# A change to a kernel

A Trainium2 kernel in raw Bass. Each change is traced through the code before it is run; then its result is given, and at the end why.

## The inputs

From the reference program:

~~~python
D_MODEL = 1024
BATCH = 1
SEQ = 512
DEPTH = 2
GRID_W = 64
CTX_LEN = 256
HEAD_DIM = 64
ROPE_THETA = 10000.0
Q_BLOCK = 128
MLA_HEADS = 8
MLA_Q_RANK = 256
MLA_KV_RANK = 128
MLA_NOPE = 64
MLA_ROPE = 32
MLA_V = 64
SWA_HEADS = 8
SWA_KV_HEADS = 2
SWA_GROUP = SWA_HEADS // SWA_KV_HEADS
WINDOW = 128
DIFF_HEADS = D_MODEL // (2 * HEAD_DIM)
D_FF = 2816
ALPHA = (2 * DEPTH) ** 0.25
BETA = (8 * DEPTH) ** -0.25
LN_EPS = 1e-5
RMS_EPS = 1e-6
NEG_INF = -1e30
N_EVEN = (DEPTH + 1) // 2
N_ODD = DEPTH // 2
EVEN_Q_SIZES = (MLA_Q_RANK, SWA_HEADS * HEAD_DIM)
EVEN_KV_SIZES = (MLA_KV_RANK, MLA_ROPE, SWA_KV_HEADS * HEAD_DIM, SWA_KV_HEADS * HEAD_DIM)
EVEN_Q_COLS = sum(EVEN_Q_SIZES)
EVEN_IN = EVEN_Q_COLS + sum(EVEN_KV_SIZES)
EVEN_OUT = MLA_HEADS * MLA_V + SWA_HEADS * HEAD_DIM
DIFF_QK_COLS = DIFF_HEADS * 2 * HEAD_DIM
ODD_IN = 3 * DIFF_QK_COLS
ODD_OUT = DIFF_HEADS * 2 * HEAD_DIM
DEPTH_2 = 1
SSM_WIDTH = D_MODEL // 2
SSM_GROUP = 16
SSM_STATE = 64
DT_MIN = 1e-3
def setup_inputs(seed=0):
    out = dict(first_inputs(seed))
    for name, value in second_inputs(seed + 1).items():
        if name != "x":
            out[name + "_2"] = value
    return out
def setup_inputs(seed=0):
    import zlib
    import numpy as np
    out = dict(_drawn_inputs(seed))
    spreads = {}
    factors = {'b_mod': 7.227,
     'ln1_g': 2.992,
     'ln1_b': 2.835,
     'ln2_g': 3.077,
     'ffn_conv_b': 8.0,
     'mla_q_norm': 8.0,
     'mla_w_qb': 5.814,
     'mla_kv_norm': 8.0,
     'swa_sink': 31.842,
     'diff_lam_q1': 8.0,
     'diff_lam_k1': 5.751,
     'diff_lam_q2': 38.0,
     'diff_lam_k2': 64.0,
     'diff_subln_g': 64.0,
     'mix_norm_g_2': 2.919,
     'ssm_lam_re_2': 200.0,
     'q_norm_g_2': 29.467,
     'k_norm_g_2': 30.691,
     'cmp_pe_2': 12.269,
     'ffn_norm_g_2': 13.573,
     'ln2_b': 4.091,
     'ssm_lam_im_2': 42.776,
     'ssm_b_re_2': 57.928,
     'ssm_b_im_2': 57.464,
     'ssm_c_re_2': 57.408,
     'ssm_c_im_2': 57.296,
     'ssm_log_dt_2': 44.368}
    for name, (base, spread) in spreads.items():
        noise = np.random.default_rng([zlib.crc32(name.encode()), seed]).standard_normal(out[name].shape)
        drawn = base * np.exp(spread * noise) if base else spread * noise
        out[name] = jnp.asarray(drawn.astype(out[name].dtype))
    for name, factor in factors.items():
        out[name] = (out[name] * factor).astype(out[name].dtype)
    return out
~~~

## The kernel

This version passes the check below. Parts that the changes do not touch are left out, as marked.

~~~python
import math
from contextlib import ExitStack
import numpy as np
import concourse.bass as bass
from concourse import mybir
F32 = mybir.dt.float32
F32R = mybir.dt.float32r
I32 = mybir.dt.int32
ALU = mybir.AluOpType
ACT = mybir.ActivationFunctionType
AX_X = mybir.AxisListType.X
P = 128
D = 1024
KD = D // P
S, L = 512, 256
T = S + L
# ... lines 17 to 19 left out
HD = 64
MLA_H, NOPE, ROPE = 8, 64, 32
MLA_D = NOPE + ROPE
SWA_H, KV_H = 8, 2
DIFF_H = 8
# ... lines 25 to 32 left out
NSA_H = 8
# ... lines 34 to 37 left out
HALF = 12
# ... lines 39 to 48 left out
    for half, ms in halves():
# ... lines 50 to 58 left out
def mod1_chunks(half, m, down=False):
    if down:
        step = HALF - 1 + m if half == 0 else None
    else:
        step = m - 1 if half == 0 else m - 1 + KD
    steps_ = MF - 1 + KD
# ... lines 65 to 75 stand in the diff
EARLY = 2 * KD
def mod_steps():
    steps, given = [], {0: EARLY, 1: 0}
    def step(where, layer, n):
# ... lines 80 to 86 left out
    for half, ms in halves():
# ... lines 88 to 100 left out
    for key in IN2:
# ... lines 102 to 116 left out
CONSTS = [("ident", 128), ("rot64", 128), ("rot32", 32), ("cos64", S), ("sin64", S),
# ... lines 118 to 120 left out
    at, out = 0, {}
# ... lines 122 to 126 left out
C_AT, C_N = columns(CONSTS)
def build(nc, io, known):
# ... lines 129 to 134 left out
    with ExitStack() as ctx:
        def sb(name, shape, dt=F32):
            return ctx.enter_context(nc.sbuf_tensor(name, shape, dt))
        X = sb("X", [P, KD, T])
# ... lines 139 to 142 left out
        Y = sb("Y", [P, Y_N])
# ... lines 144 to 147 left out
        C = sb("C", [P, C_N])
        PR = sb("PR", [P, P_N])
        MOD = sb("MOD", [P, 2, 48, 2])
        silu_c = sb("silu_c", [P, KD, 32])
        stat = sb("stat", [P, 128])
        MT = sb("MT", [P, 2, 2 * P])
        DECAY = sb("DECAY", [P, SSM_T])
        eps = sb("eps", [P, 3])
        LNC = sb("LNC", [P, 32])
        PSA = ctx.enter_context(nc.psum_tensor("PSA", [P, PS_RING, 1024], F32))
        PSF = PSA[:].rearrange("p a b -> p (a b)")
        PS = [PSA[:, i, :] for i in range(PS_RING)] + [PSF[:, 3584:4096], PSF[:, 3072:3584],
                                                       PSF[:, 512:1024], PSF[:, 1536:2048],
                                                       PSF[:, 2560:3072]]
        PAIR_T = PSF[:, 2048:3584]
        def const(name, rows=slice(0, P)):
            a, n = C_AT[name]
            return C[rows, a:a + n]
        def par(name, lo=0, n=None, rows=slice(0, P)):
            a, m = P_AT[name]
            return PR[rows, a + lo:a + lo + (m - lo if n is None else n)]
        def sem(name):
            return ctx.enter_context(nc.semaphore(name))
# ... lines 171 to 197 left out
        gate_begun = sem("gate_begun")
# ... lines 199 to 204 stand in the diff
        kcmp_squared = sem("kcmp_squared")
# ... lines 206 to 215 left out
        params_landed = sem("params_landed")
# ... lines 217 to 223 stand in the diff
        row_max = sem("row_max")
# ... lines 225 to 234 left out
        psum_filled = [sem(f"psum_filled{i}") for i in range(len(PS))]
        psum_drained = [sem(f"psum_drained{i}") for i in range(len(PS))]
        weights_landed = [sem(f"weights_landed{i}") for i in range(W_RING)]
        steps = {"act_step": 0, "dve_step": 0, "pool_step": 0, "rounded": 0, "split": 0}
        given = {}
        def one(name, key=None):
            given[name] = given.get(name, 0) + 1
            known[name, key] = given[name]
            return 1
        def value(name, key=None):
            return known.get((name, key), 1)
        def take(key, at=None):
            if at is None:
                given["jobs"] = given.get("jobs", -1) + 1
                at = given["jobs"] % PS_RING
            given["slot", at] = given.get(("slot", at), 0) + 1
            known["job", key] = (at, given["slot", at])
        def slot(key):
            return known.get(("job", key), (0, 1))[0]
        def turn(key):
            return known.get(("job", key), (0, 1))[1]
# ... lines 256 to 281 left out
        def part(buf, at, *dims):
            n = int(np.prod(dims))
            v = buf[:, at:at + n]
            if len(dims) == 1:
                return v
            names = "abcd"[:len(dims)]
            return v.rearrange(f"p ({' '.join(names)}) -> p {' '.join(names)}",
                               **dict(zip(names, dims)))
# ... lines 290 to 313 left out
        MEANS = {T: part(Y, 16896, P), S: HTMP[:, 0, S:S + P]}
        ROOTS = {T: part(Y, 17024, P), S: HTMP[:, 0, S + P:T]}
        ROOTS2, MIX_SUM = HTMP[:, 1, S:S + P], HTMP[:, 1, S + P:T]
        SQUARES = {"ln1_0": (part(Y, 10240, KD, S), part(Y, 8192, KD, L)),
# ... lines 318 to 322 left out
        for m, at, rest in ((4, 0, 7680), (5, 2048, 8192), (6, 4096, 8704), (7, 10240, 17664)):
# ... lines 324 to 330 left out
        for chunk, buf, at in ((("up", 0, 1), YS, 12288), (("gate", 0, 2), YS, 14336),
                               (("diff_in", 3), YS, 10240), (("diff_in", 4), YS, 12288),
                               (("up", 1, 1), HS, 8192), (("gate", 1, 2), HS, 10240),
                               (("in2", "u", 3), YS, 0), (("in2", "cb", 0), YS, 2048),
                               (("up", 2, 1), YS, 16384), (("gate", 2, 2), YS, 12288)):
            HOMES[chunk] = part(buf, at, 2, CHUNK)
        LN_SCALE, LN_SHIFT = (LNC[:, a:a + 16].rearrange("p (k s) -> p k s", s=2) for a in (0, 16))
# ... lines 338 to 346 left out
        GC = part(Y, 24 * T, 3, T)
# ... lines 348 to 355 stand in the diff
        CB = part(Y, 6144, 4, S)
        EC = (part(Y, 5120, 2, S), part(Y, 11264, 2, S))
        XB = (part(Y, 2048, 2, S), part(Y, 3072, 2, S))
        VB, ZB = part(Y, 18432, 2, S), part(Y, 19456, 2, S)
# ... lines 360 to 367 stand in the diff
        ETMP = part(C, spare + S, S)
        EA = MT[:].rearrange("p a b -> p (a b)").rearrange("p (c i a) -> p c i a", c=2, i=SSM_T)
        EB = silu_c[:].rearrange("p a b -> p (a b)").rearrange("p (c i a) -> p c i a", c=2, i=SSM_T)
        HID = part(Y, 15872, 2, P)
# ... lines 372 to 377 left out
        BP = {3: BB, 2: part(H32, 8192, 2, SSM_T, 32), 1: part(H32, 9216, 2, SSM_T, 32)}
# ... lines 379 to 382 left out
        NP = [part(Y, at, 1024) for at in (8192, 9216, 10240, 14848)]
        NPT = (part(Y, 11264, 1024), part(Y, 13824, 1024))
        PC = part(Y, 12288, 4, 8, 16)
        PCT = part(Y, 12800, S)
        VC = part(Y, 13312, 8, HD)
# ... lines 388 to 421 left out
        PASSES = {key: range(0 if key == "ln1_0" else 4, KD)
# ... lines 423 to 474 left out
        def nsa_width(u):
            return (u[2] + 1) * P
# ... lines 477 to 494 left out
        def _(sp):
# ... lines 496 to 507 left out
            for c in range(3, len(wplan)):
                if c == W_RING:
                    sp.dma_start(C[:], io["consts"]).then_inc(consts_landed, 16)
# ... lines 511 to 522 left out
        def _(pe):
            def mm(out, lhsT, rhs, first, last):
                return pe.matmul(out, lhsT, rhs, start=first, stop=last)
# ... lines 526 to 1076 left out
            pe.wait_ge(psum_drained[3], given["slot", 3])
# ... lines 1078 to 1113 left out
            def chunk_inputs(q):
                keys = [("bu", q, h) for h in range(2)]
# ... lines 1116 to 1121 left out
                for ri in range(2):
                    for j in range(STEP):
                        for r in range(4):
                            key, rows = keys[r // 2], slice(32 * r, 32 * r + 32)
# ... lines 1126 to 1130 left out
            def lag_kernels():
# ... lines 1132 to 1136 left out
                for later in range(2):
                    if later:
                        pe.wait_ge(observed, value("observed", 2))
                    for q in range(4):
                        for ri in range(2):
                            for r in range(4):
                                i, rows = 4 * q + r, slice(32 * r, 32 * r + 32)
# ... lines 1144 to 1168 left out
                ins.then_inc(psum_filled[slot(key)], 1)
            HIDDEN_AT = ((4, 6), (7, 8))
# ... lines 1171 to 1179 stand in the diff
                        take(key, at)
                        if turn(key) > 1:
                            pe.wait_ge(psum_drained[slot(key)], turn(key) - 1)
                chunk = ("cmp1", which, part_)
                pe.wait_ge(weights_landed[w_slot(*chunk)], w_turn(*chunk))
                w = W[:, w_slot(*chunk), :].rearrange("p (j c) -> p j c", c=256)
                for m, key in enumerate(keys):
                    for j in range(4):
                        ins = mm(PS[slot(key)][:, 0:32], w[:, j, m * P:(m + 1) * P], XKV[:, which, 4 * part_ + j, :],
                                 part_ == j == 0, part_ == j == 3)
                    if part_ == 3:
                        ins.then_inc(psum_filled[slot(key)], 1)
                if part_ < 3:
# ... lines 1193 to 1206 stand in the diff
                for m in range(2):
                    pe.wait_ge(psum_drained[slot(("hidden", 0, m))], turn(("hidden", 0, m)))
                project(("kcmp",), lambda k: wk[:, k, :], 2, lambda k, lo, n: HK[:, k, :], ((0, 32, 0),), at=7)
            def compressed_values():
                wv = W[:, w_slot("cmp2"), 256:384].rearrange("p (k c) -> p k c", k=2)
                for m in range(2):
                    pe.wait_ge(psum_drained[slot(("hidden", 1, m))], turn(("hidden", 1, m)))
                project(("vcmp",), lambda k: HID[:, k, :], 2, lambda k, lo, n: wv[:, k, :], ((0, HD, 0),), at=8)
                w_last_job(("vcmp",), "cmp2")
# ... lines 1216 to 1231 stand in the diff
            def compressed_turned():
                key = ("cmp_turned",)
                pe.wait_ge(cmp_weights, value("cmp_weights"))
                take(key, 5)
# ... lines 1236 to 1242 left out
            def values_and_gates(between):
# ... lines 1244 to 1250 left out
                for c in range(3):
# ... lines 1252 to 1266 left out
                    else:
# ... lines 1268 to 1278 stand in the diff
                if n == 3:
# ... lines 1280 to 1312 stand in the diff
                take(key, 2)
# ... lines 1314 to 1322 left out
            def nsa_output(u, n):
# ... lines 1324 to 1329 left out
                outs = [PS[slot(key)][HD * t:HD * t + HD, i * P:(i + 1) * P] for t in range(2)]
                if b == 0:
                    for t in range(2):
                        mm(outs[t], VC[:, 2 * p + t, :], PCT[:, i * P:(i + 1) * P], True, False)
                pe.wait_ge(psum_drained[slot((u, "turned"))], turn((u, "turned")))
# ... lines 1335 to 1345 stand in the diff
                if n == 1:
# ... lines 1347 to 1375 left out
        def _(act):
            def link(ins):
                n = steps["act_step"] = steps["act_step"] + 1
                ins.then_inc(act_step, 1)
                act.wait_ge(act_step, n)
            def copy_out(key, dst, rows=slice(0, P), lo=0, n=T, scale=1.0, func=ACT.Copy):
# ... lines 1382 to 1391 stand in the diff
                act.wait_ge(weights_landed[c % W_RING], 16 * (c // W_RING + 1))
# ... lines 1393 to 1404 left out
            def round_input(key, k, src, dst):
                act.wait_ge(input_made, value("input_made", (key, k)))
                act.activation(dst, src, ACT.Copy).then_inc(input_rounded, one("input_rounded", (key, k)))
            def norm_of(key):
# ... lines 1409 to 1411 left out
                def square_of(r, k):
                    lo, n, _ = ranges[r]
                    if pre:
                        tile_ = made_by(key, r, k)
                        act.wait_ge(psum_drained[slot(tile_)], turn(tile_))
                    elif k == KD - 1:
                        at = 5 if r else 4
                        act.wait_ge(psum_drained[at], turn((key, "spread", "mean", r)))
                    else:
                        act.wait_ge(centred, value("centred", (key, r, k)))
                    act.activation(SQUARES[key][r][:, k, :], X[:, k, lo:lo + n], ACT.Square)\
                        .then_inc(squared, one("squared", (key, r, k)))
# ... lines 1424 to 1428 left out
                def root_of(r):
                    q = ranges[r][1] // 4
                    act.wait_ge(psum_filled[5], turn((key, "var", r)))
                    act.activation(ROOTS[n_all][:, 0:q], PS[5][:, 256 * r:256 * r + q], ACT.Sqrt,
                                   bias=eps[:, 1:2] if pre else eps[:, 0:1]).then_inc(psum_drained[5], 1)
                    if mix:
                        act.wait_ge(mix_sums, value("mix_sums", r))
                        act.activation(ROOTS2[:, 0:q], MIX_SUM[:, 0:q], ACT.Sqrt, bias=eps[:, 2:3])\
                            .then_inc(mix_rooted, one("mix_rooted", r))
                def spread_inverse(r):
                    act.wait_ge(psum_drained[5 if r else 4], turn((key, "spread", "inverse", r)))
                def scale_and_round(r, k):
                    lo, n, s = ranges[r]
                    if k < KD and not pre:
# ... lines 1443 to 1446 left out
                        if mix:
                            act.activation(X[:, k, lo:lo + n], X[:, k, lo:lo + n], ACT.Identity,
                                           scale=par("ln2_g", 8 + k, 1), bias=par("ln2_b", 8 + k, 1))\
# ... lines 1450 to 1540 left out
            def feed_forward(f, n):
                for half, ms in halves():
# ... lines 1543 to 1546 left out
                    for m in ms:
# ... lines 1548 to 1570 left out
                        if f == 1 and m == 5:
                            act.wait_ge(angles, value("angles"))
                            act.activation(SM[:, 10, :], SM[:, 9, :], ACT.Sin)
                            act.activation(SM[:, 11, :], SM[:, 9, :], ACT.Sin, scale=0.5).then_inc(sines, one("sines"))
# ... lines 1575 to 1648 left out
            for g in range(2):
                for c in range(3):
                    more_weights(("diff_in", 16 + 4 * g + c))
                if g:
                    act.wait_ge(lambda_logs, value("lambda_logs"))
                    act.activation(stat[:, 34:36], stat[:, 32:34], ACT.Exp).then_inc(lambda_exps, one("lambda_exps"))
# ... lines 1655 to 1701 left out
            def in2(key):
# ... lines 1703 to 1707 left out
                elif what == "cc":
                    if m >= 2:
                        act.wait_ge(psum_drained[slot(("cx", m - 2))], turn(("cx", m - 2)))
                    copy_out(key, ZT[:, m % 2, :], n=S)
                elif what == "q2":
                    if m == 0:
# ... lines 1714 to 1720 stand in the diff
                ps = PS[slot(("lags",))][:, 0:S].rearrange("p (b k c) -> p k b c", b=2, c=32)
                later = X[:, :, S:T].rearrange("p k (b c) -> p k b c", c=P)
                for r in range(4):
                    rows = slice(32 * r, 32 * r + 32)
# ... lines 1725 to 1735 left out
            def hidden_keys():
                for m in range(2):
                    copy_out(("hidden", 0, m), HK[:, m, :], n=32, func=ACT.Gelu_apprx_tanh)
            def hidden_values():
                for m in range(2):
# ... lines 1741 to 1760 stand in the diff
                act.activation(KCS[:, 0:32], ps[:, 0:32], ACT.Square).then_inc(kcmp_squared, one("kcmp_squared"))
# ... lines 1762 to 1790 stand in the diff
            values_and_gates()
            for n in range(len(NSA_UNITS) + 5):
                if n == 2:
                    copy_out(("cmp_turned",), PCT, n=S)
# ... lines 1795 to 1835 left out
        def _(pool):
            def link(ins):
                n = steps["pool_step"] = steps["pool_step"] + 1
                ins.then_inc(pool_step, 1)
                pool.wait_ge(pool_step, n)
# ... lines 1841 to 1856 left out
            pool.memset(eps[:, 1:2], RMS_EPS).then_inc(constants_set, one("constants_set"))
# ... lines 1858 to 1861 left out
            pool.tensor_copy(KM[64:96, :, :], KR[64:96, :].unsqueeze(1).broadcast_to((32, MLA_H, T))).then_inc(shared_key_spread, one("shared_key_spread"))
# ... lines 1863 to 1885 left out
        def _(dve):
            def link(ins):
                n = steps["dve_step"] = steps["dve_step"] + 1
                ins.then_inc(dve_step, 1)
                dve.wait_ge(dve_step, n)
            tt, ts, stt = dve.tensor_tensor, dve.tensor_scalar, dve.scalar_tensor_tensor
            def early_sums(q):
                key = ("early", q, "sums")
                dve.wait_ge(psum_filled[slot(key)], turn(key))
                tt(MOD[:, 0, 0:16, :].rearrange("p (h c) s -> p h c s", h=2)[:, :, 2 * q:2 * q + 2, :],
                   PS[slot(key)][:, 0:8].rearrange("p (h c s) -> p h c s", h=2, c=2),
                   par("b_mod", 0, 16).rearrange("p (h c) -> p h c", h=2)[:, :, 2 * q:2 * q + 2].unsqueeze(3)
                   .broadcast_to((P, 2, 2, 2)), ALU.add).then_inc(psum_drained[slot(key)], 1)
# ... lines 1899 to 2352 left out
            for n in range(11):
# ... lines 2354 to 2371 left out
                if n == 9:
                    dve.wait_ge(psum_drained[slot(("kva_ms",))], turn(("kva_ms",)))
                    link(dve.reciprocal(RST[:, 1, :], RST[:, 1, :]))
                    stt(KVA, KVA, par("kv_norm"), RST[:, 1, :], ALU.mult, ALU.mult).then_inc(low_rank_normed, one("low_rank_normed", 1))
# ... lines 2376 to 2405 left out
            for n in range(len(units) + 6):
# ... lines 2407 to 2424 left out
                if 1 <= n <= len(units):
# ... lines 2426 to 2428 left out
                    _, s0, s1, inverse, ratio = diff_stat(n - 1)
# ... lines 2430 to 2432 left out
                    stt(p0, p1, ratio, p0, ALU.mult, ALU.add).then_inc(rows_normalised, one("rows_normalised", u))
            dve.wait_ge(head_rooted, value("head_rooted"))
            dve.reciprocal(stat[:, 96:128], stat[:, 96:128]).then_inc(head_inverted, one("head_inverted"))
# ... lines 2436 to 2455 left out
            dve.tensor_reduce(eps[:, 2:3], LN_SCALE[:, :, 1], AX_X, ALU.add)                .then_inc(mix_sums, one("mix_sums", "constant"))
            feed_forward(1, LAT)
            norm_of("ln2_1", lambda m, s: MOD[:, 1, 40 + m, s:s + 1])
            def in2(key):
# ... lines 2460 to 2465 left out
                elif what in ("kc", "vc"):
                    which = {"kc": 0, "vc": 1}[what]
                    dve.wait_ge(psum_filled[slot(key)], turn(key))
# ... lines 2469 to 2477 stand in the diff
                    dve.wait_ge(psum_drained[slot(key)], turn(key))
                    z = CX[:, m, :]
                    link(ts(CV, z, par("conv2", 8 + m, 1), None, ALU.mult))
                    link(stt(CV[:, 1:S], z[:, 0:S - 1], par("conv2", 4 + m, 1), CV[:, 1:S], ALU.mult, ALU.add))
# ... lines 2482 to 2487 left out
            def chunk_states(q):
# ... lines 2489 to 2505 left out
                for t in range(4):
                    i, cols = 4 * q + t, slice(t * CHUNKS, (t + 1) * CHUNKS)
# ... lines 2508 to 2545 left out
                dve.wait_ge(observed, value("observed", j))
# ... lines 2547 to 2565 stand in the diff
                for q in range(4):
# ... lines 2567 to 2600 stand in the diff
            mx = stat[:, 64:96]
            link(dve.tensor_reduce(mx, rows_, AX_X, ALU.max))
            link(ts(mx, mx, NEG / 10, None, ALU.max))
            tt(rows_, rows_, mx.unsqueeze(2).broadcast_to((P, 32, 16)), ALU.subtract).then_inc(cmp_shifted, one("cmp_shifted"))
            dve.wait_ge(cmp_exped, value("cmp_exped"))
# ... lines 2606 to 2612 stand in the diff
            m4 = mx.rearrange("p (i h) -> p i h", i=4)
            link(tt(m4, m4, g0, ALU.mult))
            tt(rows_, rows_, mx.unsqueeze(2).broadcast_to((P, 32, 16)), ALU.mult).then_inc(cmp_weights, one("cmp_weights"))
            for n in range(len(NSA_UNITS) + 6):
                if n in (6, 8, 10):
                    more_weights(("in2", "vg", (n - 6) // 2))
                if n < len(NSA_UNITS):
# ... lines 2620 to 2622 left out
                    both = PS[slot(key)].rearrange("p (t c) -> p t c", t=2)
# ... lines 2624 to 2627 left out
                if 2 <= n < len(NSA_UNITS) + 2:
# ... lines 2629 to 2631 left out
                    _, sums, inverse = nsa_stat(n - 2)
# ... lines 2633 to 2636 left out
                    for t in range(2):
                        rows = NP[(n - 2) % 4][:, t * S:t * S + w]
# ... lines 2639 to 2691 left out
def tiles(a):
    return a.reshape(-1, P, a.shape[-1]).transpose(1, 0, 2)
def column(v):
    return v.reshape(-1, P).T
# ... lines 2696 to 2701 stand in the diff
            return cols(i["w_mod"][key[1]], P * key[2])
# ... lines 2703 to 2721 left out
        if what in ("mix0", "mix1", "mix2", "diff_in"):
            name = {"mix0": "ab_w_out", "mix1": "diff_w_out", "mix2": "w_out_2", "diff_in": "diff_w_in"}[what]
            return cols(i[name][0], P * key[1])
        if what in ("gate", "up"):
# ... lines 2726 to 2729 left out
        if what == "down":
# ... lines 2731 to 2733 left out
            return cols(w[first:min(first + D, (HALF * P, D_FF)[half])], P * m)
        if what == "in2":
            w, name = i["w_in_2"][0], key[1]
# ... lines 2737 to 2746 stand in the diff
            return tiles(i["cmp_w1_2"][0, key[1], 512 * key[2]:512 * key[2] + 512])
        if what == "cmp2":
            wk, wv = tiles(i["cmp_w2_2"][0, 0]), tiles(i["cmp_w2_2"][0, 1])
            return np.concatenate([np.concatenate([wk, wk], 2).reshape(P, -1), wv.reshape(P, -1)], 1)
        if what == "mg":
            return cols(i["w_in_2"][0], 3352 + D * key[2] + P * key[1])
        if what == "glu":
# ... lines 2754 to 2760 stand in the diff
    for n, key in enumerate(plan):
# ... lines 2762 to 2764 left out
def pack_params(i):
    def states(v):
        return v.reshape(SSM_T, P).T
    def rows(v, n=1):
        return np.broadcast_to(v.reshape(1, -1), (P, v.size))
    cols = {
# ... lines 2771 to 2785 left out
        "kn": np.tile(i["k_norm_g_2"][0].T, (2, 1)),
# ... lines 2787 to 2790 left out
        cols[n] = np.concatenate([column(i[n][0]), column(i[n][1])], 1)
# ... lines 2792 to 2831 left out
    return np.concatenate([c[n] for n, _ in CONSTS], 1).astype(np.float32), rope32.reshape(P, -1)
# ... lines 2833 to 2846 left out
    for _ in range(2):
# ... lines 2848 to 2855 left out
~~~

## The check

Each version is built for the chip and then run in the instruction-level simulator with its race detector on. The run must end, and the outputs must be finite and agree with the reference within bounds. A version can fail by a data race, a semaphore race, a deadlock, NaN or inf, wrong values, a read of memory that it has not written, or a refusal by the build. The simulator fills memory that was never written with NaN and refuses most reads of bytes that still belong to an earlier tile.

## Change 1, to the kernel above

~~~diff
--- before.py
+++ after.py
@@ -65,11 +65,13 @@
     return range(0) if step is None or step < 0 else range(48 * step // steps_, 48 * (step + 1) // steps_)
 IN2 = ([("u", m) for m in range(4)] + [("cb", m) for m in range(4)]
        + [(w, m) for m in range(4) for w in ("cc", "cx")]
-       + [(w, g) for w in ("kc", "vc") for g in range(KV_H)] + [("q2", m) for m in range(4)]
-       + [(w, g) for g in range(KV_H) for w in ("ksel", "kwin")]
+       + [("kc", 0), ("vc", 0)] + [("q2", m) for m in (2, 3, 0, 1)] + [("ksel", 0), ("kwin", 0)]
        + [("vg", c) for c in range(3)])
-CMP_AT = [(key, ("cmp1", n // 4, n % 4)) for n, key in enumerate(IN2[18:26])] + [(("kwin", 0), ("cmp2",))]
-QK_JOBS = IN2[20:28]
+IN2_TILES = IN2[4:24]
+HIDDEN_STEP = 14
+CMP_AT = [(IN2_TILES[HIDDEN_STEP + n // 2], ("cmp1", n // 4, n % 4)) for n in range(8)] + [(("ksel", 0), ("cmp2",))]
+QK_JOBS = IN2[18:24]
+HEAD_OF = [p + 4 * t for p in range(4) for t in range(2)]
 STEP = 4
 CHUNKS = S // STEP
 TURNED_AT = {14: (3, 2), 15: (1,), 17: (0,)}
@@ -199,6 +201,8 @@
         gate_ready = sem("gate_ready")
         head_rooted = sem("head_rooted")
         head_inverted = sem("head_inverted")
+        head_inverse_ready = sem("head_inverse_ready")
+        head_columns_set = sem("head_columns_set")
         head_squared = sem("head_squared")
         input_ready = sem("input_ready")
         kcmp_normed = sem("kcmp_normed")
@@ -217,7 +221,6 @@
         phasor_parts = sem("phasor_parts")
         phasors = sem("phasors")
         pool_step = sem("pool_step")
-        qk_normed = sem("qk_normed")
         qk_squared = sem("qk_squared")
         residual_scaled = sem("residual_scaled")
         rope_done = sem("rope_done")
@@ -348,8 +351,8 @@
         U = part(H32, 8192, 4, S)
         CX = part(H32, 8192 + 2048, 4, S)
         QN = part(Y, 0, 4, S)
-        KSL = part(Y, 2048, KV_H, S)
-        KWN = part(Y, 3072, KV_H, S)
+        KSL = part(Y, 2048, S)
+        KWN = part(Y, 3072, S)
         VSL = part(Y, 4096, 4, P)
         VWN = part(Y, 4608, 4, P)
         XKV = part(Y, 5120, 2, 16, 32)
@@ -360,8 +363,9 @@
         CV = VB[:, 0, :]
         OB = part(Y, 8192, STEP - 1, 2, SSM_T, 32)
         OBJ = [OB[:, j] for j in range(STEP - 1)] + [part(Y, 0, 2, SSM_T, 32)]
-        QSQ = part(Y, 8192, 2, S)
-        QR = part(Y, 9216, 2, S)
+        QSQ = part(Y, 8192, 4, S)
+        HEAD_ROOTS = part(Y, 10240, 2, P)
+        PICK = part(Y, 20480, 64)
         ZT = part(Y, 4096, 2, S)
         spare = C_AT["cos64"][0]
         SM = part(C, spare, 32, SSM_T)
@@ -1171,9 +1175,8 @@
             def hidden(which, part_):
                 keys = [("hidden", which, m) for m in range(2)]
                 if part_ == 0:
-                    for g in range(2):
-                        key = (("kc", "vc")[which], g)
-                        pe.wait_ge(psum_drained[slot(key)], turn(key))
+                    key = (("kc", "vc")[which], 0)
+                    pe.wait_ge(psum_drained[slot(key)], turn(key))
                     for h in range(2):
                         pe.wait_ge(psum_drained[slot(("bu", 3, h))], turn(("bu", 3, h)))
                     for key, at in zip(keys, HIDDEN_AT[which]):
@@ -1193,14 +1196,34 @@
                     ins.then_inc(weights_used, last_use(*chunk))
                 else:
                     w_last_job(keys[1], *chunk)
-            def norm_sums(j, at=None):
-                key = QK_JOBS[j] + ("ms",)
-                pe.wait_ge(qk_squared, value("qk_squared", QK_JOBS[j]))
+            def norm_sums(key, jobs, at):
                 take(key, at)
                 if turn(key) > 1:
                     pe.wait_ge(psum_drained[slot(key)], turn(key) - 1)
-                mm(PS[slot(key)][:, 0:S], const("m64"), QSQ[:, j % 2, :], True, True)\
-                    .then_inc(psum_filled[slot(key)], 1)
+                pe.wait_ge(head_columns_set, value("head_columns_set"))
+                for j in jobs:
+                    pe.wait_ge(qk_squared, value("qk_squared", QK_JOBS[j]))
+                for q in range(4):
+                    for g, j in enumerate(jobs):
+                        ins = mm(PS[slot(key)][32 * g:32 * g + 32, 0:P], PICK[:, 30 - 2 * q:62 - 2 * q],
+                                 QSQ[:, j % 4, q * P:(q + 1) * P], q == 0, q == 3)
+                ins.then_inc(psum_filled[slot(key)], 1)
+            def norm_spread(which, jobs, ats):
+                pe.wait_ge(head_inverse_ready, value("head_inverse_ready", which))
+                for at in ats:
+                    key = ("inverse", which, at)
+                    take(key, at)
+                    if turn(key) > 1:
+                        pe.wait_ge(psum_drained[at], turn(key) - 1)
+                for q in range(4):
+                    for g, j in enumerate(jobs):
+                        rows, out = slice(32 * g, 32 * g + 32), PS[ats[g // 2]][:, (g % 2) * S + q * P:(g % 2) * S + q * P + P]
+                        for h in range(2):
+                            c = 32 * g + 2 * q + h
+                            ins = mm(out[HD * h:HD * h + HD, :], const("ident", rows)[:, c:c + 1].broadcast_to((32, HD)),
+                                     HEAD_ROOTS[rows, which, :], True, True)
+                            if q == 3 and h == 1 and g % 2 == 1:
+                                ins.then_inc(psum_filled[ats[g // 2]], 1)
             def compressed_keys():
                 pe.wait_ge(weights_landed[w_slot("cmp2")], w_turn("cmp2"))
                 wk = W[:, w_slot("cmp2"), 0:256].rearrange("p (k c) -> p k c", k=2)
@@ -1216,16 +1239,15 @@
             def compressed_scores():
                 pe.wait_ge(kcmp_normed, value("kcmp_normed"))
                 key = ("cmp_scores",)
-                pe.wait_ge(psum_drained[slot(("kwin", 0, "ms"))], turn(("kwin", 0, "ms")))
-                take(key, 0)
+                take(key, 1)
                 if turn(key) > 1:
                     pe.wait_ge(psum_drained[slot(key)], turn(key) - 1)
                 ps = PS[slot(key)]
                 for h in range(NSA_H):
-                    r = slice(HD * (h % 2), HD * (h % 2) + HD)
-                    g = h // 4
+                    g = h % 2
+                    r = slice(HD * g, HD * g + HD)
                     for i in range(4):
-                        at = (h % 2) * S + (i * 4 + h // 2) * 16
+                        at = g * S + (i * 4 + h // 2) * 16
                         ins = mm(ps[:, at:at + 16],
                                  QN[r, h // 2, i * P:(i + 1) * P], KC[r, g * 16:(g + 1) * 16], True, True)
                 ins.then_inc(psum_filled[slot(key)], 1)
@@ -1268,11 +1290,13 @@
                         w_last_job(("vg_out", 1), *chunk)
             def between_values(c):
                 if c == 0:
-                    norm_sums(6, 7)
-                    norm_sums(7, 1)
+                    norm_sums(("k_ms",), (4, 5), 7)
+                    norm_spread(0, range(4), (0, 1))
+                else:
+                    norm_spread(1, (4, 5), (0,))
                     compressed_scores()
             chunk_inputs(0)
-            for n, key in enumerate(IN2[4:28]):
+            for n, key in enumerate(IN2_TILES):
                 tile(key, ("in2",) + key, HS2, LAT)
                 if n % 4 == 3 and n < 12:
                     chunk_inputs(n // 4 + 1)
@@ -1280,33 +1304,32 @@
                     lag_kernels()
                 if n % 4 == 0 and 4 <= n <= 16:
                     read_out(n // 4 - 1)
-                if 14 <= n < 22:
-                    hidden((n - 14) // 4, (n - 14) % 4)
-                if n >= 18:
-                    norm_sums(n - 18, 6 if n % 2 else 4)
-                if n == 22:
+                if HIDDEN_STEP <= n < HIDDEN_STEP + 4:
+                    for step in (2 * (n - HIDDEN_STEP), 2 * (n - HIDDEN_STEP) + 1):
+                        hidden(step // 4, step % 4)
+                if n == 19:
+                    norm_sums(("q_ms",), range(4), 6)
+                if n == 18:
                     compressed_keys()
                     compressed_values()
             pe.wait_ge(kcmp_squared, value("kcmp_squared"))
             project(("kcmp_ms",), lambda k: const("m64"), 1, lambda k, lo, n: KCS[:, 0:32], ((0, 32, 0),), at=7)
-            for at in range(4):
-                pe.wait_ge(psum_drained[at], given["slot", at])
             given["jobs"] = 4 * (given["jobs"] // 4) + 3
-            for key in (("ksel", 0, "ms"), ("vcmp",)):
-                pe.wait_ge(psum_drained[slot(key)], turn(key))
+            pe.wait_ge(psum_drained[slot(("vcmp",))], turn(("vcmp",)))
             values_and_gates(between_values)
             def nsa_scores(u, n):
                 _, p, i, b = u
                 key = (u, "scores")
-                if n in (1, 16):
-                    pe.wait_ge(qk_normed, value("qk_normed", ("kwin", p // 2)))
+                if n < 2:
+                    keys = ("inverse", 1, 0)
+                    pe.wait_ge(psum_drained[slot(keys)], turn(keys))
                 take(key, n % 2)
                 if turn(key) > 1:
                     pe.wait_ge(psum_drained[slot(key)], turn(key) - 1)
                 for t in range(2):
                     r = slice(HD * t, HD * t + HD)
                     ins = mm(PS[slot(key)][:, t * S:t * S + nsa_width(u)], QN[r, p, i * P:(i + 1) * P],
-                             (KSL, KWN)[b][r, p // 2, 0:nsa_width(u)], True, True)
+                             (KSL, KWN)[b][r, 0:nsa_width(u)], True, True)
                 ins.then_inc(psum_filled[slot(key)], 1)
             def nsa_turn(u, n):
                 key, i = (u, "turned"), u[2]
@@ -1335,11 +1358,10 @@
                 for c in range(i + 1):
                     for t in range(2):
                         at = (t * (i + 1) + c) * P
-                        ins = mm(outs[t], (VSL, VWN)[b][:, c, (p // 2) * HD:(p // 2 + 1) * HD],
+                        ins = mm(outs[t], (VSL, VWN)[b][:, c, t * HD:(t + 1) * HD],
                                  NPT[n % 2][:, at:at + P], False, b == 1 and c == i)
                 if i == 3 and b:
                     ins.then_inc(psum_filled[slot(key)], 1)
-            pe.wait_ge(psum_drained[slot(("ksel", 1, "ms"))], turn(("ksel", 1, "ms")))
             for n in range(len(NSA_UNITS) + 4):
                 if n < len(NSA_UNITS):
                     nsa_scores(NSA_UNITS[n], n)
@@ -1382,10 +1404,10 @@
                 act.wait_ge(psum_filled[slot(key)], turn(key))
                 ps = PS[slot(key)]
                 act.activation(dst, ps[rows, lo:lo + n], func, scale=scale).then_inc(psum_drained[slot(key)], 1)
-            def root(key, dst, n, which, scale=1.0):
+            def root(key, dst, n, which, scale=1.0, rows=slice(0, P)):
                 act.wait_ge(psum_filled[slot(key)], turn(key))
                 ps = PS[slot(key)]
-                act.activation(dst, ps[:, 0:n], ACT.Sqrt, bias=eps[:, which:which + 1],
+                act.activation(dst, ps[rows, 0:n], ACT.Sqrt, bias=eps[rows, which:which + 1],
                                scale=scale).then_inc(psum_drained[slot(key)], 1)
             def round_weights(n):
                 c = w_index[splits[n]]
@@ -1714,7 +1736,7 @@
                         act.wait_ge(psum_filled[slot(("y", 3))], turn(("y", 3)))
                     copy_out(key, QN[:, m, :], n=S)
                 elif what in ("ksel", "kwin"):
-                    copy_out(key, {"ksel": KSL, "kwin": KWN}[what][:, m, :], n=S)
+                    copy_out(key, {"ksel": KSL, "kwin": KWN}[what], n=S)
                 more_weights(("in2",) + key)
             def keep_kernels():
                 act.wait_ge(psum_filled[slot(("lags",))], turn(("lags",)))
@@ -1741,20 +1763,16 @@
                     key = ("hidden", 1, m)
                     act.wait_ge(psum_filled[slot(key)], turn(key))
                     src = PS[slot(key)][:, 0:32].rearrange("p (g c) -> p g c", g=2)
+                    dst = HID[:, m, :].rearrange("p (h g c) -> p h g c", g=2, c=16)
                     for g in range(2):
-                        dst = HID[:, m, 64 * g:64 * g + 64].rearrange("p (h c) -> p h c", c=16)
-                        ins = act.activation(dst, src[:, g, :].unsqueeze(1).broadcast_to((P, 4, 16)),
+                        ins = act.activation(dst[:, :, g, :], src[:, g, :].unsqueeze(1).broadcast_to((P, 4, 16)),
                                              ACT.Gelu_apprx_tanh)
                     ins.then_inc(psum_drained[slot(key)], 1)
             def square_of(j):
                 what, m = QK_JOBS[j]
                 act.wait_ge(psum_drained[slot((what, m))], turn((what, m)))
-                act.activation(QSQ[:, j % 2, :], {"q2": QN, "ksel": KSL, "kwin": KWN}[what][:, m, :],
+                act.activation(QSQ[:, j % 4, :], QN[:, m, :] if what == "q2" else {"ksel": KSL, "kwin": KWN}[what],
                                ACT.Square).then_inc(qk_squared, one("qk_squared", QK_JOBS[j]))
-            def root_of(j):
-                if j >= 2:
-                    act.wait_ge(qk_normed, value("qk_normed", QK_JOBS[j - 2]))
-                root(QK_JOBS[j] + ("ms",), QR[:, j % 2, :], S, 1)
             def keep_compressed():
                 act.wait_ge(psum_filled[slot(("kcmp",))], turn(("kcmp",)))
                 ps = PS[slot(("kcmp",))]
@@ -1762,29 +1780,28 @@
                 copy_out(("kcmp",), KC, n=32)
             for key in IN2[:4]:
                 in2(key)
-            for n, key in enumerate(IN2[4:28]):
+            for n, key in enumerate(IN2_TILES):
+                if n == 16:
+                    hidden_keys()
                 if n == 18:
-                    hidden_keys()
-                    square_of(0)
-                    square_of(1)
-                if n >= 19:
-                    root_of(n - 19)
-                    square_of(n - 17)
-                if n == 22:
                     hidden_values()
-                if n == 23:
+                if n == 19:
                     keep_compressed()
                 in2(key)
+                if n == 16:
+                    square_of(0)
+                if 16 <= n < 19:
+                    square_of(n - 15)
                 if n == 3:
                     keep_kernels()
                 if n % 4 == 0 and 4 <= n <= 16:
                     q = n // 4 - 1
                     copy_out(("y", q), U[:, q, :], n=S, func=ACT.Gelu_apprx_tanh)
+            root(("q_ms",), HEAD_ROOTS[:, 0, :], P, 1)
+            square_of(4)
+            square_of(5)
             root(("kcmp_ms",), KCS[:, 32:64], 32, 1)
-            root_of(5)
-            square_of(7)
-            root_of(6)
-            root_of(7)
+            root(("k_ms",), HEAD_ROOTS[0:64, 1, :], P, 1, rows=slice(0, 64))
             act.wait_ge(cmp_shifted, value("cmp_shifted"))
             flat = PC[:].rearrange("p a b c -> p (a b c)")
             act.activation(flat, flat, ACT.Exp).then_inc(cmp_exped, one("cmp_exped"))
@@ -2469,9 +2486,11 @@
                     ps = PS[slot(key)]
                     for half in range(2):
                         rows = slice(64 * half, 64 * half + 64)
-                        src = ps[rows, 0:S].rearrange("p (b j s) -> p j b s", b=16, s=2)[:, :, :, half]
                         pe_ = par("pe", 16 * which, 16, rows).unsqueeze(2).broadcast_to((64, 16, 16))
-                        ins = tt(XKV[rows, which, :, 16 * m:16 * m + 16], src, pe_, ALU.add)
+                        for g in range(2):
+                            of = slice(64 * g, 64 * g + 64)
+                            src = ps[of, 0:S].rearrange("p (b j s) -> p j b s", b=16, s=2)[:, :, :, half]
+                            ins = tt(XKV[rows, which, :, 16 * g:16 * g + 16], src, pe_, ALU.add)
                     ins.then_inc(psum_drained[slot(key)], 1)
                 more_weights(("in2",) + key)
                 if what == "cx":
@@ -2547,19 +2566,22 @@
             def spread_values():
                 dve.wait_ge(psum_filled[slot(("vcmp",))], turn(("vcmp",)))
                 ps = PS[slot(("vcmp",))]
-                for h in range(NSA_H):
-                    a, _ = C_AT["head_rows"]
-                    ins = ts(VC[:, h, :], ps[:, 0:HD], C[:, a + h:a + h + 1], None, ALU.mult)
-                ins.then_inc(psum_drained[slot(("vcmp",))], 1)
+                tt(VC, ps[:, 0:HD].unsqueeze(1).broadcast_to((P, NSA_H, HD)),
+                   const("head_rows").unsqueeze(2).broadcast_to((P, NSA_H, HD)), ALU.mult)\
+                    .then_inc(psum_drained[slot(("vcmp",))], 1)
             def norm_heads(j):
                 what, m = QK_JOBS[j]
-                buf, gain = {"q2": (QN, stat[:, 38:39]), "ksel": (KSL, par("kn", 1, 1)),
+                buf, gain = {"q2": (QN[:, m, :], stat[:, 38:39]), "ksel": (KSL, par("kn", 1, 1)),
                              "kwin": (KWN, par("kn", 2, 1))}[what]
-                dve.wait_ge(psum_drained[slot((what, m, "ms"))], turn((what, m, "ms")))
-                r = QR[:, j % 2, :]
-                link(dve.reciprocal(r, r))
-                stt(buf[:, m, :], buf[:, m, :], gain, r, ALU.mult, ALU.mult)\
-                    .then_inc(qk_normed, one("qk_normed", QK_JOBS[j]))
+                key = ("inverse", j // 4, j % 4 // 2)
+                dve.wait_ge(psum_filled[slot(key)], turn(key))
+                ins = stt(buf, buf, gain, PS[slot(key)][:, (j % 2) * S:(j % 2 + 1) * S], ALU.mult, ALU.mult)
+                if j % 2:
+                    ins.then_inc(psum_drained[slot(key)], 1)
+            def invert_roots(which):
+                key, roots = ((("q_ms",), HEAD_ROOTS[:, 0, :]), (("k_ms",), HEAD_ROOTS[0:64, 1, :]))[which]
+                dve.wait_ge(psum_drained[slot(key)], turn(key))
+                dve.reciprocal(roots, roots).then_inc(head_inverse_ready, one("head_inverse_ready", which))
             link(ts(stat[:, 38:39], par("qn"), HD ** -0.5, None, ALU.mult))
             def add_skip():
                 dve.wait_ge(psum_drained[slot(("lags",))], turn(("lags",)))
@@ -2567,34 +2589,36 @@
                     ins = stt(lag_kernel(0, q), const("ident"), par("ssm_d", q, 1), lag_kernel(0, q),
                               ALU.mult, ALU.add)
                 ins.then_inc(kernels_ready, one("kernels_ready"))
-            for n, key in enumerate(IN2[4:28]):
+            for n, key in enumerate(IN2_TILES):
                 if n % 4 == 0 and n < 16:
                     chunk_states(n // 4)
                 if n < STEP:
                     observe(n)
                 if n in (6, 10):
                     chunk_phasors(n // 4 + 1)
-                if n == 23:
+                if n == 19:
                     spread_values()
-                if n >= 19:
-                    norm_heads(n - 19)
+                if n == 16:
+                    link(dve.memset(PICK, 0.0))
+                    dve.memset(PICK[0:HD, 30:31], 1.0 / HD)
+                    dve.memset(PICK[HD:P, 31:32], 1.0 / HD).then_inc(head_columns_set, one("head_columns_set"))
                 in2(key)
                 if n == 3:
                     add_skip()
+            invert_roots(0)
             dve.wait_ge(psum_drained[slot(("kcmp_ms",))], turn(("kcmp_ms",)))
             link(dve.reciprocal(KCS[:, 32:64], KCS[:, 32:64]))
             stt(KC, KC, par("kn", 0, 1), KCS[:, 32:64], ALU.mult, ALU.mult).then_inc(kcmp_normed, one("kcmp_normed"))
-            norm_heads(5)
-            norm_heads(6)
+            invert_roots(1)
+            for j in range(6):
+                norm_heads(j)
             dve.wait_ge(psum_filled[slot(("cmp_scores",))], turn(("cmp_scores",)))
             ps = PS[slot(("cmp_scores",))]
             mask = const("cmp_mask").rearrange("p (a c) -> p a c", a=4)
-            for i in range(4):
-                for odd in range(2):
-                    at = odd * S + 64 * i
-                    ins = tt(PC[:, i].rearrange("p (h o) c -> p h o c", o=2)[:, :, odd, :],
-                             ps[:, at:at + 64].rearrange("p (h c) -> p h c", c=16),
-                             mask[:, i, :].unsqueeze(1).broadcast_to((P, 4, 16)), ALU.add)
+            for odd in range(2):
+                ins = tt(PC[:, :, odd::2, :],
+                         ps[:, odd * S:odd * S + 256].rearrange("p (i h c) -> p i h c", i=4, c=16),
+                         mask.unsqueeze(2).broadcast_to((P, 4, 4, 16)), ALU.add)
             ins.then_inc(psum_drained[slot(("cmp_scores",))], 1)
             dve.wait_ge(psum_drained[slot(("cmp_scores",))], turn(("cmp_scores",)))
             rows_ = PC[:].rearrange("p a b c -> p (a b) c")
@@ -2606,7 +2630,6 @@
             link(dve.tensor_reduce(mx, rows_, AX_X, ALU.add))
             link(ts(mx, mx, 1e-30, None, ALU.max))
             link(dve.reciprocal(mx, mx))
-            norm_heads(7)
             for j in range(2):
                 dve.wait_ge(psum_drained[slot(("vg_out", j))], turn(("vg_out", j)))
             g0 = GT[:].rearrange("p i (h b) -> p i h b", b=3)[:, :, :, 0]
@@ -2696,6 +2719,8 @@
 def pack_weights(i):
     def cols(w, at, n=P):
         return tiles(w[:, at:at + n])
+    def by_pair(w, n):
+        return np.concatenate([w[:, n * h:n * h + n] for h in HEAD_OF], 1)
     def one(key):
         what = key[0]
         if what == "mod":
@@ -2737,10 +2762,11 @@
             at = {"u": 0, "cb": 512, "cc": 1024, "cx": 1536, "q2": 2048, "kc": 2560, "vc": 2688,
                   "ksel": 2816, "kwin": 3072, "vg": 0}[name]
             if name in ("kc", "vc", "ksel", "kwin"):
-                at += 64 * key[2]
-                return tiles(np.concatenate([w[:, at:at + 64]] * 2, 1))
+                return cols(w, at)
+            if name == "q2":
+                return cols(by_pair(w[:, 2048:2560], HD), P * key[2])
             if name == "vg":
-                both = tiles(np.concatenate([w[:, 2944:3072], w[:, 3200:3328], w[:, 3328:3352]], 1))
+                both = tiles(np.concatenate([w[:, 2944:3072], w[:, 3200:3328], by_pair(w[:, 3328:3352], 3)], 1))
                 return both[:, 3 * key[2]:3 * key[2] + 3]
             return cols(w, at + P * key[2])
         if what == "cmp1":
@@ -2754,7 +2780,8 @@
             glu = i["ssm_w_glu_2"][0]
             return np.concatenate([cols(glu, P * key[1]), cols(glu, D + P * key[1])], 1)
         if what == "ycy":
-            return np.concatenate([cols(i["conv_w_out_2"][0], P * key[1]), cols(i["nsa_w_o_2"][0], P * key[1])], 1)
+            heads = by_pair(i["nsa_w_o_2"][0].T, HD).T
+            return np.concatenate([cols(i["conv_w_out_2"][0], P * key[1]), cols(heads, P * key[1])], 1)
         raise KeyError(key)
     plan = plan_weights()
     out = np.zeros((len(plan), P, CHUNK), np.float32)
~~~

### Trace

1. The hunks, in order.
 - `IN2`, `IN2_TILES`, `CMP_AT`, `QK_JOBS`, `HEAD_OF`: 20 tiles in place of 24, q2 in the order 2,3,0,1, one kc/vc/ksel/kwin each.
 - Semaphores: `head_inverse_ready` and `head_columns_set` added, `qk_normed` removed.
 - Buffers: `KSL`/`KWN` lose a dimension; `QSQ` is Y 8192..10240, `HEAD_ROOTS` Y 10240..10496, `PICK` Y 20480..20544; `QR` goes.
 - PE: `hidden` wait, `norm_sums`, `norm_spread`, `compressed_scores` in slot 1, `between_values`, tile loop, removed waits, `nsa_scores`, `nsa_output`.
 - ACT: `root` rows, k copies, HID layout, `square_of`, loop and tail.
 - DVE: XKV gather, `spread_values`, `norm_heads`, `invert_roots`, PICK memsets, mask add.
 - Host packing: `by_pair` for q2, gates and `nsa_w_o_2`.

2. Tile indices. `IN2[4:24]` gives cb at n=0..3, cc/cx at 4..11, kc 12, vc 13, q2 m=2,3,0,1 at 14..17, ksel 18, kwin 19. `IN2[18:24]` is those six jobs. Hidden steps at n=14..17 run (0,0),(0,1) first and (1,2),(1,3) last, matching `CMP_AT`; `compressed_keys` is at 18. The counts agree.

3. Does the early q2 write hit `OBJ[3]`, at Y 0..1024? Tiles 14 and 15 write QN m=2,3, at Y 1024..2048, outside it. m=0 comes at n=16, behind `act.wait_ge(psum_filled[slot(("y", 3))]...)`. The reordering explains itself, and this closes.

4. Head order. `HEAD_OF` is 0,4,1,5,2,6,3,7, so pair p holds heads p and p+4, with key group t on partitions 64t. `compressed_scores` uses `g = h % 2`, `nsa_scores` uses r with `KSL[r]`, `nsa_output` takes VSL columns t*64. HID is laid out (h g c), g inner, and q2, gates and output rows are permuted alike. Consistent.

5. XKV. For half 0, g=1 it reads PSUM rows 64..127 and writes SBUF rows 0..63, columns 16..31. Only one tensor input is in PSUM; all four combinations of half and g are written before the increment. `hidden` waits on that one kc or vc drain.

6. `norm_sums`, first trip: q=0 takes PICK 30:62, so output row 0 gets partitions 0..63 and row 1 gets 64..127, weight 1/64. q=3 takes 24:56, moving them to rows 6 and 7. Rows 8..31 receive zeros from the zero memset, so the later Sqrt with eps is finite. `start` at q==0 clears only quadrant g, since M=32; each group is in its own quadrant. PICK is covered by `head_columns_set` on the last memset; the first memset is linked, and the middle one writes other partitions but precedes the signalled one on the same engine without its own increment. The Trainium skill calls the VectorE queue strict FIFO. The earlier owner of Y 20480..20544 could be `GC` (18432..20736); its last read is in left-out lines, so nothing is concluded.

7. PSUM layout, needed for the new placements. The slice ends at 4096 and the slots are 1024 wide, so there are four slots of two 512-column banks. PS[1] is PSF 1024:2048, banks 2 and 3. PS[7] is PSF 1536:2048, bank 3: the upper half of slot 1. PS[6] is bank 1: the upper half of slot 0. Each list index has its own `psum_filled` and `psum_drained`, so aliases are not ordered by the per-slot check.

8. `norm_spread(0, range(4), (0, 1))` writes `PS[ats[g // 2]][:, (g % 2) * S + q * P:...]`. g=0 goes to bank 0, g=1 to bank 1, g=2 to bank 2, g=3 to bank 3. First trip of g=3, q=0: PSF columns 1536:1664, partitions 0..63 for h=0 and 64..127 for h=1.

9. Bank 1 question: may g=1 overwrite `q_ms` in PS[6]? `invert_roots(0)` waits `psum_drained` of `("q_ms",)`, set by the ACT root, then increments `head_inverse_ready`; PE waits for that. Closed.

10. Bank 3 question: who lives there just before? `project(("kcmp_ms",)... at=7)` and then `norm_sums(("k_ms",), (4, 5), 7)`. The latter writes PS[7] rows 0..63, columns 0..127, that is PSF 1536:1664. kcmp_ms is safe: norm_sums waits `psum_drained[7]` to turn-1.
 k_ms itself is read by ACT: `root(("k_ms",), HEAD_ROOTS[0:64, 1, :], P, 1, rows=slice(0, 64))`, after `psum_filled[7]` reaches the k_ms turn. The very next PE call is norm_spread(0), whose g=3 matmul at q=0, h=0 writes exactly those rows and columns with `start`.

11. Can a PE wait between the two stand behind the ACT read? There are three candidates. `head_inverse_ready` at `value(..., 0)`, the first increment: it comes from `invert_roots(0)`, which needs q_ms only; the increment after k_ms is the second, from `invert_roots(1)`. `psum_drained[0]` to turn-1 and `psum_drained[1]` to turn-1: earlier jobs of those slots, not index 7. Could such an earlier drain be an ACT instruction after root(k_ms)? The next ACT wait is `cmp_shifted`, which needs cmp_scores, which PE issues after norm_spread; so a drain behind it would stop the kernel rather than order it. No wait on k_ms's drain stands between.

12. The consequence: ACT's read of PSF 1536:1664 and PE's g=3 write have no order. The Trainium skill states that a TensorE write and a ScalarE read in one bank and quadrant at once raise PSUM_COLLISION, and that PSUM should be guarded by bank. Here even the bytes coincide. ACT can start as soon as k_ms is filled, and PE goes on straight to the spread matmuls. By contrast the pre-change pair put sums at PS[7] and in the lower bank of slot 1 with `0:S`, columns that did not meet.

13. Remaining places. `norm_spread(1, (4, 5), (0,))` needs the second `head_inverse_ready` and slot 0's DVE drain; both precede. `compressed_scores` in slot 1 waits the drain of inverse (0,1), given by job 3. Its QN reads for jobs 0,1 are covered too, because job 1's drain comes earlier on the same DVE queue and slot 0's drain was awaited by norm_spread(1). HEAD_ROOTS is produced before each read. The identity columns `32g+2q+h` match the HEAD_ROOTS rows; different row groups go to different banks.

14. Weighing: indexing and packing hold together, and the left-out GC lifetime is only an unknown. The alias of PS[7] with the upper half of PS[1] gives an unordered PE write over an ACT read on every schedule. Altered k norms would follow only if PE got ahead, and the race detector meets the pair first. The forecast is a data race in PSUM bank 3.

Verdict before the run: it fails with a data race (chance of passing: 7 in 100).

### Result

The version failed with a data race.

~~~text
PsumBankConflict: PSUM bank conflict (core 0): Activation READ(PSA) and the earlier PE WRITE(PSA) both use PSUM bank 3, partitions 0-31, and nothing orders them: the earlier instruction is PE instruction #11476 and engine Activation is only synchronized with PE instructions through #11469.
Prior Instruction I-14175 :  PE Matmult out=[dt.float32@PSA_set+1536:[[4096, 64], [1, 128]]] in=[dt.float32@Y_set+2000896:[[20736, 32], [1, 128]], dt.float32@C_set+182208:[[1897, 32], [0, 64]]] start_tensor_calc=True stop_tensor_calc=True tile_size=(32, 64) tile_position=(96, 0) 
Current Instruction I-20499 : ACT Activation wait:S[psum_filled7]>=5 out=[dt.float32@Y_set+10368:[[20736, 64], [1, 128]]] in=[dt.float32@PSA_set+1536:[[4096, 64], [1, 128]], dt.float32@eps_set+1:[[3, 64], [1, 1]], 1, 0] func=ActivationFunctionType.Sqrt  update:S[psum_drained7]++1
~~~

## Trying a fix

Steps 11 and 12 found this. PE #11476, the seventh matmul of `norm_spread(0)` (PSA+1536, tile row 96), follows k_ms's last, #11469, which `psum_filled7`>=5 covers. The ACT Sqrt's `psum_drained[7]` increment must be awaited between `norm_sums` and that spread; both placements can stay.

~~~diff
--- before.py
+++ after.py
@@ -1292,4 +1292,5 @@
                 if c == 0:
                     norm_sums(("k_ms",), (4, 5), 7)
+                    pe.wait_ge(psum_drained[slot(("k_ms",))], turn(("k_ms",)))
                     norm_spread(0, range(4), (0, 1))
                 else:
~~~

The drain is incremented by the very Sqrt that reads bank 3, so every spread write follows it. No circular wait appears: ACT reaches that root after the q_ms root, two squares and the kcmp_ms root, none of which needs the spread. No buffer or count changes. The remaining risk is a later fault hidden so far, likely in slots or buffer lifetimes that left-out lines of `values_and_gates` decide. Chance of passing: 80 in 100.

The patched version passed the check.

The run confirms the wait as a cure: the Sqrt has read the key sums before the spread overwrites them; the patched version was not run on a chip. The change's layout stays. Given up is the overlap of that read with the spread's g=0 to g=2 matmuls, which lie outside bank 3; a wait before g=3's first matmul would also serve. The forecast's remark on left-out lines of `values_and_gates` was a guess.

## Why change 1 failed

By the Trainium skill's PSUM page, two engines in one bank and quadrant need an order, whichever names the views carry. In the printed lines before the change, PE wrote, of slot 1, only the lower bank while the sums stood in `PS[7]`. The first score matmuls in slot 1's upper half came after the wait on `("ksel", 1, "ms")`, which the change removed. A chip could be harmed: simultaneous access raises a collision, and PE going first destroys the sums.

The trace in hindsight. The forecast was right. Steps 7, 8, 10 and 11 hold and decided it: the alias of `PS[7]` with slot 1's upper half, the shared block, and the three waits that miss the drain of the key sums.

Step 14's condition "only if PE got ahead" is what the failing run recorded, since the PE write was the earlier access. The word "only" is too narrow, because a read that collides with a PE write on a chip can also return wrong data. The values that this would have given are not shown.

Step 13's slot drains depend partly on the left-out body of `values_and_gates`, and step 6 left the lifetime of `GC` open because its last read is not printed. The patched version passed, and the simulator reported nothing at either place. The trace named no second fault, and none appeared.

To carry over. When a write reaches a further PSUM bank, list every other view of that bank and check that each access by another engine in the same quadrants is ordered with the write, because a drain count kept per list index does not by itself cover an alias.
